# A change to a kernel

A Trainium2 kernel in raw Bass. Each change is traced through the code before it is run; then its result is given, and at the end why.

## The inputs

From the reference program:

~~~python
D_MODEL = 1024
BATCH = 1
SEQ = 256
DEPTH = 1
PLE_DIM = 256
D_CONF = D_MODEL // 2
D_SC = D_MODEL // 2
N_GROUPS_CONF = 8
N_GROUPS_SC = 8
CONF_KERNEL = 31
SC_KERNEL = 3
FFN_KERNEL = 3
D_FF = 2816
EPS = 1e-6
W_IN_COLS = 2 * D_CONF + 3 * D_SC + 2 * D_MODEL
HEAD_DIM = 64
SWA_Q_HEADS = 8
SWA_KV_HEADS = 2
SWA_GROUP = SWA_Q_HEADS // SWA_KV_HEADS
WINDOW = 128
DIFF_HEADS = 4
DIFF_V_DIM = 2 * HEAD_DIM
SWA_WIDTH = SWA_Q_HEADS * HEAD_DIM
DIFF_WIDTH = DIFF_HEADS * DIFF_V_DIM
MIX_WIDTH = SWA_WIDTH + DIFF_WIDTH
QA_COLS = SWA_Q_HEADS * HEAD_DIM
KA_COLS = SWA_KV_HEADS * HEAD_DIM
VA_COLS = SWA_KV_HEADS * HEAD_DIM
QB_COLS = DIFF_HEADS * 2 * HEAD_DIM
KB_COLS = DIFF_HEADS * 2 * HEAD_DIM
VB_COLS = DIFF_HEADS * DIFF_V_DIM
IN_COLS = QA_COLS + KA_COLS + VA_COLS + QB_COLS + KB_COLS + VB_COLS
Q_BLOCK = 128
D_FF_2 = 4 * D_MODEL
CONV_WIDTH = 3
_drawn_inputs = setup_inputs
def setup_inputs(seed=0):
    out = dict(first_inputs(seed))
    for name, value in second_inputs(seed + 1).items():
        if name != "x":
            out[name + "_2"] = value
    return out
def setup_inputs(seed=0):
    import zlib
    import numpy as np
    out = dict(_drawn_inputs(seed))
    spreads = {}
    factors = {'b_gate': 8.0,
     'ln_a_b': 4.768,
     'conv_f_b': 4.076,
     'g_ple': 5.335,
     'diff_lq1_2': 6.161,
     'diff_lk1_2': 5.218,
     'conv_b_2': 3.421,
     'diff_lq2_2': 64.0,
     'diff_lk2_2': 64.0}
    for name, (base, spread) in spreads.items():
        noise = np.random.default_rng([zlib.crc32(name.encode()), seed]).standard_normal(out[name].shape)
        drawn = base * np.exp(spread * noise) if base else spread * noise
        out[name] = __import__('jax').numpy.asarray(drawn.astype(out[name].dtype))
    for name, factor in factors.items():
        out[name] = (out[name] * factor).astype(out[name].dtype)
    return out
~~~

## The kernel

This version passes the check below. Parts that the changes do not touch are left out, as marked.

~~~python
import math
from contextlib import ExitStack
import numpy as np
import concourse.bass as bass
from concourse import mybir
P = 128
TOK = 256
D = 1024
DC = D // P
D_CONF = D_SC = 512
CK = D_CONF // P
TAPS_A, TAPS_B, TAPS_F = 31, 3, 3
# ... lines 13 to 17 left out
HD = 64
EPS = 1e-6
SWA_HEADS, DIFF_HEADS = 8, 4
LAMBDA_INIT = 0.8 - 0.6 * math.exp(-0.3 * 0)
# ... lines 22 to 59 left out
LATE_STEP = 16
OUT2_BEGUN = 4
OUT2_SIDE = (4, 5)
def make_steps():
    steps = [dict(unit=u if u < len(IN2_TILES) else None, copies=[], v_trans=None, pair=None,
                  score=None, trans=None, pv=None, y_sum=None, y_scale=None, y_chunks=[], out2=None)
# ... lines 66 to 75 left out
    for i in range(5):
        at = (7 if i == 0 else 7 + 2 * i) + 5
        steps[at]["y_sum"], steps[at + 1]["y_scale"] = i, i
        steps[at + 2]["y_chunks"] = [0, 1] if i == 0 else [3 + i]
        if i == 0:
            steps[at + 3]["y_chunks"] = [2, 3]
    there = 0
    for n, step in enumerate(steps):
        if 0 <= n - len(IN2_TILES) < OUT2_BEGUN:
            step["out2"] = (n - len(IN2_TILES), there)
        there += len(step["y_chunks"])
# ... lines 87 to 90 left out
for _step in STEPS:
    _tiles = [IN2_TILES[_step["unit"]]] if _step["unit"] is not None else []
    _y_tiles = [("y", _c) for _c in _step["y_chunks"][:1] if _c < LATE_Y]
    _v_tiles = [("v_T", _step["v_trans"])] if _step["v_trans"] is not None else []
# ... lines 95 to 98 left out
CHUNK0 = {}
_n = 0
for _name, _chunks in [("h_in", DC), ("s", CK), ("a", CK), ("mix", DC), ("f", FC), ("y", DC), ("f2", FC2)]:
    CHUNK0[_name] = _n
# ... lines 103 to 112 left out
ALL_ADDED = ("up", "gate")
SQ, ADD = {}, {}
for _name in NORMS:
    for _c in range(CK if _name == "ln" else DC):
        for _key in [("final", _c), ("final_g", _c)] if _name == "final" else [(_name, _c)]:
            SQ[_key] = len(SQ) + 1
            if _name != "up2" and 0 < _c < (CK if _name == "ln" else DC) - (_name not in ALL_ADDED):
                ADD[_key] = len(ADD) + 1
SQ_SRC0 = {"up": 0, "gate": DC, "final": 2 * DC, "up2": 3 * DC}
SCALES = {"in": 1, "up": 2, "gate": 3, "final": 4, "up2": 5}
SCALED0 = {"in": 0, "up": IN_DEFERRED, "gate": IN_DEFERRED + 2 * FC,
           "up2": IN_DEFERRED + 2 * FC + DC}
# ... lines 125 to 130 stand in the diff
assert sum(CONV_STEPS[:LN_MEAN]) >= 2 * TAPS_A
def on_pool(u):
    if UNIT0["in2"] <= u < UNIT0["up2"] + LEAD:
        return False
    if u < UNIT0["b_out"]:
        return 4 <= u and (u % 2 == 1 or u % RING == 0 and u > IN_DEFERRED)
    if u < UNIT0["up"]:
        return u % 2 == 1 and u not in (UNIT0["ple"] + 1, UNIT0["ple"] + 3)
    if UNIT0["gate"] + LEAD <= u < UNIT0["in2"] or u == UNIT0["down"] + LEAD:
        return False
    return u % RING == 3 and u != UNIT0["up"] + LEAD
VEC_COLS = [("g_mix", DC), ("b_gate", 2 * DC), ("conv_a_w", CK * TAPS_A), ("conv_a_b", CK),
            ("ln_a_g", CK), ("ln_a_b", CK), ("conv_b_w", CK * TAPS_B), ("g_ffn", DC),
            ("conv_f_w", FC * TAPS_F), ("conv_f_b", FC), ("g_ple", DC), ("g_final", DC),
            ("attn_pre_g_2", DC), ("swa_out_g_2", 4), ("diff_subln_g_2", 1), ("attn_post_g_2", DC),
# ... lines 146 to 165 left out
def tile_release():
    r = {}
    for i in range(CK):
        r[2 * i], r[2 * i + 1] = ("pad_ready", i + 1), ("sig_ready", i + 1)
        r[8 + 3 * i], r[9 + 3 * i] = ("sig_ready", CK + i + 1), ("sconv_step", 3 * i + 3)
        r[10 + 3 * i] = ("op_lo", CHUNK0["s"] + i + 1)
        r[TILE0["b_out"] + i] = ("mix_step", i + 1)
        r[TILE0["ple"] + i] = ("branch_ready", i + 1)
        r[TILE0["a_out"] + i] = ("op_lo", CHUNK0["mix"] + 2 * i + 2)
    for n in range(2 * DC):
        r[20 + n] = ("gates_ready", n + 1)
    for c in range(DC):
        r[TILE0["o"] + c] = ("sq_src", SQ_SRC0["up"] + c + 1)
        r[TILE0["down"] + c] = ("sq_src", SQ_SRC0["gate"] + c + 1)
        r[TILE0["gate"] + c] = ("sq_src", SQ_SRC0["final"] + c + 1)
        r[TILE0["out2"] + c] = ("branch_ready", 4 + c + 1)
    for j in range(FC):
        r[TILE0["up"] + 2 * j] = ("taps_done", 2 * j + 2)
        r[TILE0["up"] + 2 * j + 1] = ("src_ready", CHUNK0["f"] + j + 1)
# ... lines 185 to 191 stand in the diff
def build(nc, d):
    f32, f32r = mybir.dt.float32, mybir.dt.float32r
    ALU, ACT, AX = mybir.AluOpType, mybir.ActivationFunctionType, mybir.AxisListType
    ds = bass.ds
    with ExitStack() as ctx:
        sem = lambda name: ctx.enter_context(nc.semaphore(name))
        at = [(nc.sbuf_base + 31) // 32 * 32]
        def aligned(offset, size):
            step = 64 if size >= 1024 else 32
            return (offset + step - 1) // step * step
        def sb(name, shape, dt=f32, offset=None, past=0):
            size = 4 * math.prod(shape[1:])
            if offset is not None:
                return nc.alloc_sbuf_tensor_at(name, shape, dt, offset=offset)
            at[0] = aligned(at[0] - past, size) + past
            t = nc.alloc_sbuf_tensor_at(name, shape, dt, offset=at[0])
            at[0] += size
# ... lines 209 to 215 stand in the diff
        lexp = sb("lexp", [P, 2])
        neg_lam = sb("neg_lam", [P, 1])
        sinks = sb("sinks", [P, SWA_HEADS])
        mean_sq = sb("mean_sq", [P, 4])
        inv_ms = sb("inv_ms", [P, 2])
        rstd_in2 = sb("rstd_in2", [P, 2])
        rstd, post_rstd = sb("rstd", [P, 4]), sb("post_rstd", [P, 2])
        minus_half = sb("minus_half", [P, 8])
        o_ss = sb("o_ss", [P, 2, 2])
        o_ms, o_rstd = sb("o_ms", [P, 2]), sb("o_rstd", [P, 2])
        zeros, unused = ones_over[:, P + 1:P + 2], ones_over[:, P + 2:P + 3]
# ... lines 227 to 243 left out
        src = [sb(f"src{i}", [P, TOK]) for i in range(2)]
# ... lines 245 to 288 left out
        y_a, y_b = place("y_a", [P, 2, 512]), place("y_b", [P, 2, 512])
        y_hi, y_lo = place("y_hi", [P, DC, TOK], f32r), place("y_lo", [P, DC, TOK], f32r)
# ... lines 291 to 293 left out
        y_ss = place("y_ss", [P, 5, 2])
        y_ms, y_rstd = place("y_ms", [P, 5, 2]), place("y_rstd", [P, 5, 2])
        bank = [ctx.enter_context(nc.psum_tensor(f"bank{i}", [P, 512], f32)) for i in range(8)]
        stat, rbc = bank[4], bank[5]
        a_pad = [bank[6], bank[7], bank[4], bank[5]]
        a_value = [pad[:, TAPS_A - 1:TAPS_A - 1 + TOK] for pad in a_pad]
        late_y = [bank[6], bank[7]]
        score_ps, probT_ps, pv_ps = [bank[6], bank[7]], bank[4], bank[5]
        def y_tile(c):
            if c >= LATE_Y:
                return late_y[(c - LATE_Y) % 2][:, 0:TOK]
            half = c % 2 if c < 4 else 0
# ... lines 306 to 311 stand in the diff
            return bank[UP2_BANKS[0]][:, TOK:] if name == "up2" else stat
        def rbc_of(name):
            return bank[UP2_BANKS[1]][:, TOK:] if name == "up2" else rbc
        def ff_tile(name, n, turn):
            if name == "up2":
                return bank[UP2_BANKS[RING * (turn % 2) + n]][:, 0:TOK]
            return bank[slot(TILE0[name] + n)][:, 0:TOK]
        def in_tile(u):
            if u < IN_DEFERRED:
                return a_value[IN_VALUES.index(u)] if u in IN_VALUES else bank[IN_BANKS[u]][:, 0:TOK]
            return bank[slot(u)][:, 0:TOK]
        def s_tile(i):
# ... lines 324 to 344 left out
        src_ready = sem("src_ready")
        first_in, first_hi, first_lo = sem("first_in"), sem("first_hi"), sem("first_lo")
        op_hi, op_lo = sem("op_hi"), sem("op_lo")
# ... lines 348 to 361 left out
        gg_ready = sem("gg_ready")
# ... lines 363 to 397 left out
        y_ms_done, y_rstd_done, y_norm = sem("y_ms_done"), sem("y_rstd_done"), sem("y_norm")
        yT_done = sem("yT_done")
# ... lines 400 to 421 left out
        def _(sp):
            def load(name, i, wait, col=0):
                s, n = wait
                if n is not None:
# ... lines 426 to 481 left out
        def _(pool):
            nc.gpsimd.memset(minus_half[:], -0.5).then_inc(pool_const, 1)
            pool.wait_ge(pool_const, 1)
            def rest_of_unit(u, it=0, blocks=None):
                if u < N_UNITS and on_pool(u):
# ... lines 487 to 489 left out
                    nc.gpsimd.tensor_tensor(w_lo[s][:, cols], raw[s][:, cols],
                                            w_hi[s][:, cols].bitcast(f32), ALU.subtract
# ... lines 492 to 517 left out
            for u in range(1, UNIT0["b_out"] - 1):
# ... lines 519 to 521 left out
                if u in (24, 26):
                    c = u // 2 - 12
                    pool.wait_ge(p_hi_ready, c + 1)
                    nc.gpsimd.tensor_tensor(p_lo[:, c, :], p_raw[:, c, :],
                                            p_hi[:, c, :].bitcast(f32), ALU.subtract
# ... lines 527 to 567 left out
            nc.gpsimd.tensor_tensor(rstd_in2[:], rstd[:, 0:2], rstd[:, 2:4], ALU.mult
                                    ).then_inc(rstd_ready, 1)
            for n, step in enumerate(STEPS):
                if step["y_scale"] is not None:
                    i = step["y_scale"]
                    pool.wait_ge(y_ms_done, i + 1)
                    nc.gpsimd.tensor_tensor(y_rstd[:, i, :], y_ms[:, i, :], minus_half[:, 0:2],
                                            ALU.pow).then_inc(y_rstd_done, 1)
                if 0 < n <= len(IN2_TILES):
                    rest_of_unit(UNIT0["in2"] + n + LEAD)
                if 3 <= n < 3 + DC:
# ... lines 579 to 583 left out
                    nc.gpsimd.tensor_scalar(X[:, c, :], X[:, c, :], vcol("g_final", c), None,
                                            ALU.mult).then_inc(x_final, 1)
                    pool.wait_ge(x_final, 2 * c + 1)
                    nc.gpsimd.tensor_tensor(X[:, c, :], X[:, c, :], scales[:, 1, :], ALU.mult
# ... lines 588 to 618 left out
        def _(act):
            def round_unit(u, it=0, blocks=None):
# ... lines 621 to 627 left out
                nc.scalar.activation(hi_of(u)[:, cols], raw[s][:, cols], ACT.Copy).then_inc(hi_ready, 1)
# ... lines 629 to 631 left out
            def square(name, c, source, scale=1.0):
# ... lines 633 to 648 left out
                nc.scalar.activation(to, source, ACT.Square, scale=scale).then_inc(sq_ready, 1)
            def gained(name, c, gain):
                nc.scalar.activation((h2_hi if name in ("in", "in2") else h_hi)[:, c, :],
                                     X[:, c, :], ACT.Copy, scale=gain).then_inc(h_hi_ready, 1)
# ... lines 653 to 656 left out
            def keep_scales(name, parts=1):
                act.wait_ge(rbc_ready, NORM[name] + 1)
                nc.scalar.activation(scales[:, 0:parts, :].rearrange("p s t -> p (s t)"),
                                     rbc_of(name)[:, 0:parts * TOK], ACT.Copy).then_inc(scales_ready, 1)
            def round_chunk(n, hi):
                act.wait_ge(src_ready, n + 1)
                nc.scalar.activation(hi, src[n % 2][:], ACT.Copy).then_inc(op_hi, 1)
# ... lines 664 to 670 left out
            for c in range(DC):
                act.wait_ge(x_in[c // 2], 16)
                gained("in", c, g_first[:, c:c + 1])
                if c == 1:
                    act.wait_ge(first_in, 16)
                    nc.scalar.activation(w_hi[0][:, first_half(0)], raw[0][:, first_half(0)], ACT.Copy
                                         ).then_inc(first_hi, 1)
                if c == 3:
                    act.wait_ge(raw_in[0], 16)
                    nc.scalar.activation(w_hi[0][:, first_half(1)], raw[0][:, first_half(1)], ACT.Copy
# ... lines 681 to 693 left out
            def round_in(c):
                round_chunk(CHUNK0["h_in"] + c, h_hi[:, c, :])
# ... lines 696 to 712 left out
            def round_s(i):
                act.wait_ge(src_ready, CHUNK0["s"] + i + 1)
                nc.scalar.activation(s_hi[:, i, :], s_tile(i), ACT.Copy).then_inc(op_hi, 1)
            act.wait_ge(p_in, 16)
            for c in range(2):
                nc.scalar.activation(p_hi[:, c, :], p_raw[:, c, :], ACT.Copy
                                     ).then_inc(p_hi_ready, 1)
            for i in range(CK):
                for r in range(3):
# ... lines 722 to 725 left out
                    if r == 0:
                        act.wait_ge(unit_done, u + 1)
                        act.wait_ge(pad_ready, i + 1)
                        nc.scalar.activation(ev[i][:], in_tile(u), ACT.Copy
                                             ).then_inc(sig_ready, 1)
            act.wait_ge(vec_in, 16)
            for n in range(2 * DC):
# ... lines 733 to 742 left out
                nc.scalar.activation(g[:, c, :], in_tile(u), ACT.Sigmoid,
                                     bias=vcol("b_gate", b)).then_inc(gates_ready, 1)
            def keep_embedding(i):
                act.wait_ge(unit_done, UNIT0["ple"] + i + 1)
                nc.scalar.activation(branch[:, 2 * i:2 * i + 2, :].rearrange("p c t -> p (c t)"),
                                     bank[slot(TILE0["ple"] + i)][:], ACT.Copy
                                     ).then_inc(branch_ready, 1)
            def silu_sigmoid(c):
                act.wait_ge(ln_step, CK + c + 1)
                nc.scalar.activation(ev[c][:], conv[:, c, :], ACT.Sigmoid,
                                     bias=vcol("ln_a_b", c), scale=vcol("ln_a_g", c)
                                     ).then_inc(silu_ready, 1)
            def round_a(c):
                round_chunk(CHUNK0["a"] + c, a_hi[:, c, :])
# ... lines 757 to 765 left out
            round_a(2)
            ahead(UNIT0["b_out"] + 3)
            round_a(3)
            for i in range(4):
                ahead(UNIT0["ple"] + i)
                keep_embedding(i)
            for i in range(4):
                ahead(UNIT0["a_out"] + i)
                act.wait_ge(src_ready, CHUNK0["mix"] + 2 * i + 2)
                nc.scalar.activation(h2_hi[:, 2 * i:2 * i + 2, :].rearrange("p c t -> p (c t)"),
                                     bank[slot(TILE0["a_out"] + i)][:], ACT.Copy).then_inc(op_hi, 2)
            for c in range(DC):
# ... lines 778 to 784 stand in the diff
                nc.scalar.activation(ev[q][:], cg[q][:], ACT.Gelu_apprx_tanh).then_inc(gelu_ready, 1)
            def keep_x(b):
                act.wait_ge(xT_done, b + 1)
                for half in range(2):
                    nc.scalar.activation(X_tok[:, b, o_cols(half)], xT_ps[b][half][:], ACT.Copy
                                         ).then_inc(xT_kept, 1)
            def keep_branch_tok(b, half):
                act.wait_ge(branchT_done, b + 1)
                nc.scalar.activation(branch_tok[:, b, o_cols(half)], branch_ps[b][half][:], ACT.Copy,
                                     scale=post_rstd[:, b:b + 1]).then_inc(branchT_kept, 1)
            def feed_forward(name, it, value_conv, w, b, first=False, last_blocks=None, turn=0):
                base, n0 = UNIT0[name], FF_CHUNK0[name]
                per_pair = 2 if value_conv else 1
                for n in range(RING):
# ... lines 799 to 817 left out
                    if r == 0 or value_conv:
                        act.wait_ge(scaled, RING * it + (SCALED0[name] + n + 1))
                        col = per_pair * j + r
                        nc.scalar.activation((cg if r == 0 else cv)[q][:],
                                             ff_tile(name, n, turn), ACT.Identity,
                                             bias=vcol(b, col), scale=vcol(w, 3 * col + 2)
                                             ).then_inc(tap_ready, 1)
                    if r == 1 and not (first and q == 0):
                        round_hidden(n0, j - 1, 1 - q)
# ... lines 827 to 831 left out
            for n in range(DC):
# ... lines 833 to 835 left out
                if n == 0:
                    round_hidden(CHUNK0["f"], FC - 1, 1)
                ahead(UNIT0["down"] + 2 * n + 1)
                if n > 0:
                    gained_and_squared("gate", "gate", n - 1, vcol("g_ple", n - 1))
            gained_and_squared("gate", "gate", DC - 1, vcol("g_ple", DC - 1))
            def final_chunk(c):
                gained_and_squared("final", "in2", c, gg[:, c:c + 1])
                square("final_g", c, X[:, c, :], vcol("g_final", c))
            act.wait_ge(gg_ready, 1)
# ... lines 846 to 862 left out
            def copy_v(i):
# ... lines 864 to 866 left out
                nc.scalar.activation(to, bank[slot(IN2_TILE["v_T", i])][:, 0:TOK].rearrange(
                    "p (b n) -> p b n", b=2), ACT.Copy).then_inc(v_ready, 1)
# ... lines 869 to 873 left out
                                         accum_out=row_sum[:, m, b:b + 1]).then_inc(exp_done, 1)
            def copy_prob_T(m):
                act.wait_ge(trans_done, m + 1)
                if m >= 2:
                    act.wait_ge(pv_done, m - 1)
                nc.scalar.activation(prob_T[m % 2][:], probT_ps[:, 0:3 * P], ACT.Copy
                                     ).then_inc(probT_done, 1)
            def y_squares(i):
                act.wait_ge(y_done, 2 * (8 if i == 0 else 8 + 2 * i))
                for b in range(2):
                    part = y_a[:, b, :] if i == 0 else y_b[:, b, P * (i - 1):P * i]
                    if 2 * i + b:
# ... lines 886 to 894 stand in the diff
                    keep_scales("final", 2)
                    act.wait_ge(lam_step, 2)
                    nc.scalar.activation(lexp[:], lsum[:], ACT.Exp).then_inc(lam_exp, 1)
                if step["v_trans"] is not None:
                    copy_v(step["v_trans"])
                if step["trans"] is not None:
# ... lines 901 to 910 stand in the diff
                    ahead(UNIT0["in2"] + n)
            def keep_branch(name, norm, c, unit, gain):
                act.wait_ge(unit_done, unit + 1)
                source = out2_tile(c)
                square(norm, c, source)
                nc.scalar.activation(branch[:, c, :], source, ACT.Copy, scale=vcol(gain, c)
                                     ).then_inc(branch_ready, 1)
            for c in range(DC):
                u = UNIT0["out2"] + c
                if c > len(OUT2_SIDE):
                    ahead(u)
                if c == OUT2_BEGUN:
# ... lines 923 to 926 left out
            for c in range(DC):
                gained_and_squared("up2", "up2", c, vcol("ffn_pre_g_2", c))
# ... lines 929 to 935 left out
            def o_squares(half, b):
# ... lines 937 to 942 left out
                nc.scalar.activation(o_sq[:], o_tile(half, b)[:], ACT.Square, scale=D ** -0.5,
                                     accum_out=o_ss[:, b, half:half + 1]).then_inc(o_ss_done, 1)
            for r in range(32):
# ... lines 946 to 948 left out
                if r == 1:
                    round_hidden(CHUNK0["f2"], FC2 - 1, 1)
# ... lines 951 to 955 left out
        def _(dve):
            def rest_of_unit(u, it=0, blocks=None):
# ... lines 958 to 962 left out
                nc.vector.tensor_tensor(lo_of(u)[:, cols], raw[s][:, cols],
                                        hi_of(u)[:, cols].bitcast(f32), ALU.subtract
# ... lines 965 to 968 left out
            def gained_rest(name, c, gain):
                hi, lo = (h2_hi, h2_lo) if name in ("in", "in2") else (h_hi, h_lo)
                dve.wait_ge(h_hi_ready, DEFERRED0[name] + c + 1)
                nc.vector.scalar_tensor_tensor(lo[:, c, :], X[:, c, :], gain,
                                               hi[:, c, :].bitcast(f32), ALU.mult, ALU.subtract
# ... lines 974 to 982 left out
            def mean_square(name):
# ... lines 984 to 993 left out
                nc.vector.tensor_tensor(mean_sq[:, 2:4], stat[:, 2:4], inv_ms[:], ALU.mult
# ... lines 995 to 998 left out
            def scale_in(u):
# ... lines 1000 to 1002 left out
                nc.vector.tensor_tensor(in_tile(u), in_tile(u), scales[:, 0, :], ALU.mult
                                        ).then_inc(scaled, 1)
            def scale_tile(name, n, t, u, it=0, turn=0):
# ... lines 1006 to 1009 left out
                nc.vector.tensor_tensor(tile, tile, scales[:, 0, :], ALU.mult).then_inc(scaled, 1)
            def src_free(n):
                if n >= 2:
                    dve.wait_ge(op_lo, n - 1)
            def rest_of_chunk(n, hi, lo):
                dve.wait_ge(op_hi, n + 1)
                nc.vector.tensor_tensor(lo, src[n % 2][:], hi.bitcast(f32), ALU.subtract
                                        ).then_inc(op_lo, 1)
# ... lines 1018 to 1023 left out
            def rest_of_first(half, here, done):
                dve.wait_ge(*here)
                nc.vector.tensor_tensor(w_lo[0][:, first_half(half)], raw[0][:, first_half(half)],
                                        w_hi[0][:, first_half(half)].bitcast(f32), ALU.subtract
# ... lines 1028 to 1043 left out
            def conv_steps(first, last):
                for n in range(first, min(last, 2 * TAPS_A)):
                    pair, k = divmod(n, TAPS_A)
                    tap = TAPS_A - 1 if k == 0 else k - 1
                    for r in range(2):
                        i = 2 * pair + r
                        w = vcol("conv_a_w", i * TAPS_A + tap)
                        if k == 0:
                            dve.wait_ge(pad_ready, i + 1)
                            nc.vector.tensor_scalar(conv[:, i, :], a_pad[i][:, tap:tap + TOK],
                                                    w, vcol("conv_a_b", i), ALU.mult, ALU.add
                                                    ).then_inc(conv_step, 1)
                        else:
                            dve.wait_ge(conv_step, 2 * n + r - 1)
                            nc.vector.scalar_tensor_tensor(conv[:, i, :], a_pad[i][:, tap:tap + TOK],
                                                           w, conv[:, i, :], ALU.mult, ALU.add
# ... lines 1060 to 1067 left out
            def in_sources(first):
                for c in (first, first + 1):
                    n = CHUNK0["h_in"] + c
                    src_free(n)
                    nc.vector.scalar_tensor_tensor(src[n % 2][:], X[:, c, :], g_first[:, c:c + 1],
                                                   rbc[:, 0:TOK], ALU.mult, ALU.mult
                                                   ).then_inc(src_ready, 1)
            def in_rests(first):
                for c in (first, first + 1):
                    rest_of_chunk(CHUNK0["h_in"] + c, h_hi[:, c, :], h_lo[:, c, :])
            def pad_a(i):
                dve.wait_ge(sig_ready, i + 1)
                nc.vector.tensor_tensor(a_value[i], in_tile(2 * i), ev[i][:], ALU.mult
# ... lines 1081 to 1096 left out
            dve.wait_ge(src_ready, CHUNK0["h_in"] + DC)
# ... lines 1098 to 1106 left out
            def rest_s(i):
                dve.wait_ge(op_hi, CHUNK0["s"] + i + 1)
                nc.vector.tensor_tensor(s_lo[:, i, :], s_tile(i), s_hi[:, i, :].bitcast(f32),
                                        ALU.subtract).then_inc(op_lo, 1)
            for i in range(CK):
                for r in range(3):
                    u = 8 + 3 * i + r
                    ahead(u)
                    if r == 1:
                        dve.wait_ge(sig_ready, CK + i + 1)
                        dve.wait_ge(unit_done, u + 1)
                        nc.vector.tensor_tensor(cv_pad[:, i, TAPS_B - 1:], in_tile(u),
                                                ev[i][:], ALU.mult).then_inc(pad_ready, 1)
                    if r == 2:
                        dve.wait_ge(sconv_step, 3 * i + 3)
                        dve.wait_ge(unit_done, u + 1)
                        nc.vector.tensor_tensor(s_tile(i), s_tile(i), sconv[:, i % 2, :], ALU.mult
                                                ).then_inc(src_ready, 1)
# ... lines 1125 to 1127 left out
                    if r == 1:
                        sc = in_tile(u)
                        dve.wait_ge(pad_ready, CK + i + 1)
                        nc.vector.tensor_scalar(sc, cv_pad[:, i, 2:2 + TOK],
                                                vcol("conv_b_w", 3 * i + 2), None, ALU.mult
                                                ).then_inc(sconv_step, 1)
                        for tap in (0, 1):
                            dve.wait_ge(sconv_step, 3 * i + 1 + tap)
                            nc.vector.scalar_tensor_tensor(sc if tap == 0 else sconv[:, i % 2, :],
                                                           cv_pad[:, i, tap:tap + TOK],
                                                           vcol("conv_b_w", 3 * i + tap), sc,
                                                           ALU.mult, ALU.add).then_inc(sconv_step, 1)
# ... lines 1140 to 1144 left out
            def gate_branch(i):
                dve.wait_ge(unit_done, UNIT0["b_out"] + i + 1)
                dve.wait_ge(gates_ready, DC)
                nc.vector.tensor_tensor(mix[:, 2 * i:2 * i + 2, :],
                                        bank[slot(TILE0["b_out"] + i)][:],
                                        gate_b[:, 2 * i:2 * i + 2, :], ALU.mult
                                        ).then_inc(mix_step, 1)
            dve.wait_ge(mean_ready, 1)
            for c in range(CK):
                nc.vector.tensor_tensor(conv[:, c, :], conv[:, c, :], rbc[:, 0:TOK],
                                        ALU.subtract).then_inc(ln_step, 1)
# ... lines 1156 to 1161 left out
            def scale_chunk(c):
                nc.vector.tensor_tensor(conv[:, c, :], conv[:, c, :], rbc[:, 0:TOK], ALU.mult
                                        ).then_inc(ln_step, 1)
            def affine(c):
                dve.wait_ge(ln_step, CK + c + 1)
                nc.vector.tensor_scalar(tmp[c][:], conv[:, c, :], vcol("ln_a_g", c),
                                        vcol("ln_a_b", c), ALU.mult, ALU.add).then_inc(affine_done, 1)
            def silu_chunk(c):
                n = CHUNK0["a"] + c
                dve.wait_ge(silu_ready, c + 1)
                dve.wait_ge(affine_done, c + 1)
                src_free(n)
                nc.vector.tensor_tensor(src[n % 2][:], tmp[c][:], ev[c][:], ALU.mult
                                        ).then_inc(src_ready, 1)
            def rest_a(c):
                rest_of_chunk(CHUNK0["a"] + c, a_hi[:, c, :], a_lo[:, c, :])
# ... lines 1178 to 1187 left out
            affine(2)
            scale_chunk(3)
            silu_chunk(2)
            rest_a(1)
            affine(3)
            silu_chunk(3)
            rest_a(2)
            ahead(UNIT0["b_out"] + 3)
            rest_a(3)
            gate_branch(3)
            for i in range(4):
                ahead(UNIT0["ple"] + i)
# ... lines 1200 to 1205 stand in the diff
            dve.wait_ge(lam_step, 1)
            nc.vector.reduce_sum(lsum[:], lprod[:], axis=AX.X).then_inc(lam_step, 1)
            def pair_of(tile, i):
                return tile[:, 2 * i:2 * i + 2, :].rearrange("p c t -> p (c t)")
            def gated(i):
                dve.wait_ge(unit_done, UNIT0["a_out"] + i + 1)
                dve.wait_ge(gates_ready, 2 * DC)
                tile = bank[slot(TILE0["a_out"] + i)][:]
                nc.vector.tensor_tensor(tile, tile, pair_of(gate_a, i), ALU.mult).then_inc(mix_step, 1)
            def mixed(i):
                dve.wait_ge(mix_step, 4 + i + 1)
                tile = bank[slot(TILE0["a_out"] + i)][:]
                nc.vector.tensor_tensor(tile, tile, pair_of(mix, i), ALU.add).then_inc(src_ready, 2)
            def rest_mixed(i):
                dve.wait_ge(op_hi, CHUNK0["mix"] + 2 * i + 2)
                nc.vector.tensor_tensor(pair_of(h2_lo, i), bank[slot(TILE0["a_out"] + i)][:],
                                        pair_of(h2_hi, i).bitcast(f32), ALU.subtract
                                        ).then_inc(op_lo, 2)
# ... lines 1224 to 1231 left out
            def add_to_x(name, c, source, wait):
                dve.wait_ge(*wait)
                nc.vector.tensor_tensor(X[:, c, :], source, X[:, c, :], ALU.add
                                        ).then_inc(sq_src, 1)
            for c in range(DC):
# ... lines 1237 to 1240 left out
                if c > 0:
                    gained_rest("up", c - 1, vcol("g_ffn", c - 1))
            gained_rest("up", DC - 1, vcol("g_ffn", DC - 1))
            ahead(UNIT0["o"] + DC - 1)
            def rest_of_hidden(n0, j, q):
                dve.wait_ge(op_hi, j + (n0 + 1))
                nc.vector.tensor_tensor(f_lo[:, ds(j, 1), :], src[q][:],
                                        f_hi[:, ds(j, 1), :].bitcast(f32), ALU.subtract
                                        ).then_inc(op_lo, 1)
            def tap(name, k, tile, c, source, col, w):
# ... lines 1251 to 1254 left out
                nc.vector.scalar_tensor_tensor(c[:, k:TOK], source[:, 0:TOK - k],
                                               vcol(w, 3 * col + (2 - k)), c[:, k:TOK],
                                               ALU.mult, ALU.add).then_inc(taps_done, 1)
            def value_tap(name, k, j, q, w, turn):
                tap(name, k, 2 * j + 1, cv[q], ff_tile(name, 2 * q + 1, turn), 2 * j + 1, w)
            def multiply(name, j, q, value_conv):
# ... lines 1261 to 1267 left out
                dve.wait_ge(op_lo, j + (FF_CHUNK0[name] - 1))
                nc.vector.tensor_tensor(src[q][:], value, ev[q][:], ALU.mult
                                        ).then_inc(src_ready, 1)
            def feed_forward(name, it, value_conv, w, first=False, last_blocks=None, turn=0):
                base, t0, n0 = UNIT0[name], TILE0[name], FF_CHUNK0[name]
                per_pair = 2 if value_conv else 1
                for n in range(RING):
# ... lines 1275 to 1286 left out
                    if r == 0:
                        if begun and value_conv:
                            value_tap(name, 1, j - 1, 1 - q, w, turn_before)
                        if not first:
                            rest_of_hidden(n0, j - 2, q)
# ... lines 1292 to 1306 left out
            for c in range(DC):
                u = UNIT0["down"] + 2 * c
                if c == 0:
                    rest_of_hidden(CHUNK0["f"], FC - 2, 0)
                    multiply("up", FC - 1, 1, False)
                ahead(u)
                if c == 0:
                    rest_of_hidden(CHUNK0["f"], FC - 1, 1)
                ahead(u + 1)
                add_to_x("gate", c, bank[slot(TILE0["down"] + c)][:, 0:TOK], (unit_done, u + 2))
                if c > 0:
                    gained_rest("gate", c - 1, vcol("g_ple", c - 1))
            gained_rest("gate", DC - 1, vcol("g_ple", DC - 1))
            for c in range(DC + 1):
# ... lines 1321 to 1326 left out
                if c > 0:
                    tile = bank[slot(TILE0["gate"] + c - 1)][:, 0:TOK]
                    dve.wait_ge(pg_ready, c)
                    nc.vector.tensor_tensor(tile, tile, branch[:, c - 1, :], ALU.mult
                                            ).then_inc(res_step, 1)
                    add_to_x("final", c - 1, tile, (res_step, c))
                if c > 1:
                    gained_rest("in2", c - 2, gg[:, c - 2:c - 1])
                if 1 < c < DC - 1:
                    ahead(UNIT0["gate"] + c)
            gained_rest("in2", DC - 1, gg[:, DC - 1:DC])
            ahead(UNIT0["gate"] + DC - 1)
            def copy_out(tile, unit):
                kind, i = tile
                source = bank[slot(IN2_TILE[tile])]
                dve.wait_ge(unit_done, UNIT0["in2"] + unit + 1)
                dve.wait_ge(scales_ready, SCALES["final"])
                scale = HD ** -0.5 if kind[0] == "q" else 1.0
# ... lines 1345 to 1349 left out
                nc.vector.scalar_tensor_tensor(to, source[:, 0:TOK], scale, scales[:, 0, :],
                                               ALU.mult, ALU.mult).then_inc(copied, 1)
            def biased_max(m):
# ... lines 1353 to 1360 left out
                nc.vector.scalar_tensor_tensor(
# ... lines 1362 to 1364 left out
                    ALU.mult, ALU.add).then_inc(bias_done, 1)
# ... lines 1366 to 1369 left out
            def denominators(m):
# ... lines 1371 to 1377 left out
                nc.vector.tensor_scalar(rden[:, m, :], rden[:, m, :], neg_lam[:, 0:1], None,
                                        ALU.mult).then_inc(den_done, 1)
            def scaled_output(m):
# ... lines 1381 to 1383 left out
                for b in range(2):
                    if kind == "swa":
                        nc.vector.tensor_scalar(y_a[:, b, HD * h:HD * (h + 1)],
                                                pv_ps[:, HD * b:HD * (b + 1)],
                                                rden[:, m, b:b + 1], None, ALU.mult
                                                ).then_inc(y_done, 1)
                    else:
                        y, pv = y_b[:, b, P * h:P * (h + 1)], pv_ps[:, P * b:P * (b + 1)]
                        if part == 0:
                            nc.vector.tensor_scalar(y, pv, rden[:, m, b:b + 1], None, ALU.mult
                                                    ).then_inc(y_done, 1)
                        else:
                            dve.wait_ge(y_done, 2 * m)
                            nc.vector.scalar_tensor_tensor(y, pv, rden[:, m, b:b + 1], y, ALU.mult,
                                                           ALU.add).then_inc(y_done, 1)
            def y_mean_square(i):
# ... lines 1400 to 1423 stand in the diff
                if n == 0:
                    mean_square("final")
                if n < 3:
                    ahead(UNIT0["in2"] + n)
                if n == 4:
                    dve.wait_ge(lam_exp, 1)
                    nc.vector.scalar_tensor_tensor(neg_lam[:], lexp[:, 1:2], LAMBDA_INIT,
                                                   lexp[:, 0:1], ALU.subtract, ALU.subtract
# ... lines 1432 to 1458 stand in the diff
                    ahead(UNIT0["in2"] + n - 1)
            def scale_branch(c):
                nc.vector.tensor_tensor(tmp[c % 4][:], branch[:, c, :], rbc[:, 0:TOK], ALU.mult
                                        ).then_inc(res_step, 1)
            for c in range(1 + len(OUT2_SIDE), DC):
                ahead(UNIT0["out2"] + c)
            mean_square("post")
            dve.wait_ge(branch_ready, 4 + DC)
            dve.wait_ge(rbc_ready, NORM["post"] + 1)
            for c in range(DC):
                if c >= 4:
                    dve.wait_ge(sq_src, SQ_SRC0["up2"] + c - 3)
# ... lines 1471 to 1476 left out
                if c > 1:
                    gained_rest("up2", c - 2, vcol("ffn_pre_g_2", c - 2))
            for c in (DC - 2, DC - 1):
                gained_rest("up2", c, vcol("ffn_pre_g_2", c))
# ... lines 1481 to 1491 left out
            def with_gain(half, b):
                dve.wait_ge(o_ss_done, 2 * half + b + 1)
                nc.vector.tensor_tensor(o_gain[:, b, o_cols(half)], o_tile(half, b)[:],
                                        post_gain[:, o_cols(half)], ALU.mult).then_inc(o_gained, 1)
# ... lines 1496 to 1499 left out
            def add_result(b, half):
                dve.wait_ge(o_gained, 2 * half + b + 1)
                nc.vector.scalar_tensor_tensor(X_tok[:, b, o_cols(half)], o_gain[:, b, o_cols(half)],
                                               o_rstd[:, b:b + 1], X_tok[:, b, o_cols(half)],
                                               ALU.mult, ALU.add).then_inc(out_ready, 1)
# ... lines 1505 to 1510 left out
            for r in range(32):
                if r == 0:
                    value_tap("up2", 1, FC2 - 1, 1, "conv_w_2", 1)
                    rest_of_hidden(CHUNK0["f2"], FC2 - 2, 0)
# ... lines 1515 to 1519 left out
                if r == 2:
                    rest_of_hidden(CHUNK0["f2"], FC2 - 1, 1)
# ... lines 1522 to 1538 left out
        sems = dict(pad_ready=pad_ready, sig_ready=sig_ready, src_ready=src_ready,
                    mix_step=mix_step, branch_ready=branch_ready, gates_ready=gates_ready,
                    ms_ready=ms_ready, sq_src=sq_src, pg_ready=pg_ready, taps_done=taps_done, copied=copied,
                    v_ready=v_ready, sconv_step=sconv_step, op_lo=op_lo)
        @block.tensor
        def _(pe):
# ... lines 1545 to 1550 left out
            def products(ps, s, block0, ks, hi, lo, start, stop, ready=None, w=None):
                w_of = w or (w_hi[s], w_lo[s])
                for n, k in enumerate(ks):
                    if ready is not None:
# ... lines 1555 to 1562 left out
            def lagging(tiles, ks, hi, lo, hi_here, lo_here, start, stop):
                for k in list(ks) + [None]:
                    if k is not None:
# ... lines 1566 to 1570 left out
                    if k != ks[0]:
                        behind = ks[-1] if k is None else k - 1
                        pe.wait_ge(*lo_here(behind))
                        for ps, s in tiles:
                            last = nc.tensor.matmul(ps, w_hi[s][:, behind * P:(behind + 1) * P],
                                                    lo[:, behind, :], start=False,
                                                    stop=stop and k is None)
                            if stop and k is None:
                                last.then_inc(unit_done, 1)
            def chunk_rounded(name):
                return lambda k: (op_hi, CHUNK0[name] + k + 1)
            def deferred_rounded(name):
                return lambda k: (h_hi_ready, DEFERRED0[name] + k + 1)
            def chunk_ready(name):
                return lambda k: (op_lo, CHUNK0[name] + k + 1)
            def deferred_ready(name):
                return lambda k: (h_lo_ready, DEFERRED0[name] + k + 1)
            def mean_squares(name):
# ... lines 1589 to 1600 left out
                for n in range(len(parts)):
                    for b in range(2):
                        for k, part in enumerate(sums):
                            if part is last_sq and b == 0:
# ... lines 1605 to 1803 left out
            def transposes(m):
                pe.wait_ge(exp_done, 2 * (m + 1))
                source = pieces(m)
                if m >= 1:
                    pe.wait_ge(probT_done, m)
                for n in range(3):
                    last = nc.tensor.transpose(probT_ps[:, n * P:(n + 1) * P], source[:, n, :],
# ... lines 1811 to 1821 left out
                    pe.wait_ge(y_done, 2 * m)
                pt = prob_T[m % 2]
                nc.tensor.matmul(pv_ps[:, 0:width], pt[:, 0:P], v[:, 0, cols], start=True, stop=True)
                nc.tensor.matmul(pv_ps[:, width:2 * width], pt[:, P:2 * P], v[:, 0, cols],
                                 start=True, stop=False)
                nc.tensor.matmul(pv_ps[:, width:2 * width], pt[:, 2 * P:3 * P], v[:, 1, cols],
                                 start=False, stop=True).then_inc(pv_done, 1)
            def y_transposes(c):
                if ("y", c) in IN2_TILE:
                    bank_free(IN2_TILE["y", c])
                elif c < LATE_Y:
                    pass
# ... lines 1834 to 1840 stand in the diff
                    last = nc.tensor.transpose(y_tile(c)[:, b * P:(b + 1) * P], y, ident[:])
                last.then_inc(yT_done, 1)
            def out2_part(i, first, end):
                u, t = UNIT0["out2"] + i, TILE0["out2"] + i
                if first == 0:
                    unit_here(u)
                    if i == OUT2_SIDE[0]:
                        pe.wait_ge(probT_done, N_MAPS)
                    elif i == OUT2_SIDE[1]:
                        pe.wait_ge(y_done, 2 * N_MAPS)
                    else:
                        bank_free(t)
                last = products(out2_tile(i), slot(u), first, range(first, end), y_hi, y_lo,
# ... lines 1854 to 1856 left out
            for n, step in enumerate(STEPS):
                if n >= len(IN2_TILES) and step["out2"] is not None:
# ... lines 1859 to 1865 left out
                elif n > 1 and step["unit"] is not None:
                    project(step["unit"])
                if n != LATE_STEP:
                    for c in step["y_chunks"]:
                        y_transposes(c)
                if step["pv"] is not None:
                    value_product(step["pv"])
                if step["v_trans"] is not None:
                    transpose_v(step["v_trans"])
                if step["trans"] is not None:
                    transposes(step["trans"])
                if step["pair"] is not None:
                    score_pair(step["pair"])
                if n == LATE_STEP:
                    for c in step["y_chunks"]:
# ... lines 1881 to 1945 left out
            for half in range(2):
# ... lines 1947 to 1949 left out
                for r in range(by_unit):
                    u, end = UNIT0["down2"] + 16 * half + r, r == FC2 // 2 - 1
                    unit_here(u)
                    if half == 0:
                        for k in (2 * r, 2 * r + 1):
                            pe.wait_ge(*chunk_ready("f2")(k))
# ... lines 1956 to 1974 left out
def units_of(w, k_blocks, order=None):
    K, N = w.shape
    t = w.reshape(K // P, P, N // P, P).transpose(2, 0, 1, 3)
    if order is not None:
# ... lines 1979 to 2038 left out
~~~

## The check

Each version is built for the chip and then run in the instruction-level simulator with its race detector on. The run must end, and the outputs must be finite and agree with the reference within bounds. A version can fail by a data race, a semaphore race, a deadlock, NaN or inf, wrong values, a read of memory that it has not written, or a refusal by the build. The simulator fills memory that was never written with NaN and refuses most reads of bytes that still belong to an earlier tile. The race detector takes semaphore waits and drains, with what follows from them, as order. Queue order serves between TensorE's matmuls and transposes, except in the row-tile case below; on another engine it does not order a compute instruction's write after an earlier compute instruction's read, whatever the distance. It also counts as data races, when nothing orders them, two engines on one PSUM bank and 32-partition quadrant, reads included; two matmuls from different row tiles of one tiling mode into one bank and quadrant; and two Pool instructions in which different Q7 cores both read or both write the same 16 partitions, the cores being counted from each operand's start partition. A wait on an engine's compute instruction covers its earlier compute instructions. Most reads of SBUF or PSUM bytes last written under another tensor's name are refused, padding included.

## Change 1, to the kernel above

~~~diff
--- before.py
+++ after.py
@@ -125,6 +125,7 @@
 TAP0 = {"up": 0, "up2": FC}
 TAPS_DONE0 = {"up": 0, "up2": 2 * FC}
 GELU0 = {"up": 0, "up2": FC}
+SRC_BEFORE = {CHUNK0["f"]: CHUNK0["f"], CHUNK0["f2"]: CHUNK0["f2"] - DC}
 FF_CHUNK0 = {"up": CHUNK0["f"], "up2": CHUNK0["f2"]}
 CONV_STEPS = [0 if u < 8 else (2, 1, 2)[(u - 8) % 3] if u < 20 else 3 if u < LN_MEAN else 0
               for u in range(36)]
@@ -185,7 +186,7 @@
     for t in range(2 * FC2):
         r[TILE0["up2"] + t] = ("taps_done", TAPS_DONE0["up2"] + 2 * t + 2)
     for tile, t in IN2_TILE.items():
-        r[t] = ("src_ready", CHUNK0["y"] + tile[1] + (2 if tile[1] < 4 else 1)) if tile[0] == "y" else \
+        r[t] = ("op_lo", CHUNK0["y"] + tile[1] + (2 if tile[1] < 4 else 1)) if tile[0] == "y" else \
             ("v_ready", tile[1] + 1) if tile[0] == "v_T" else ("copied", COPIED[tile])
     return r
 RELEASE = tile_release()
@@ -209,7 +210,7 @@
             return t
         vec = sb("vec", [P, N_VEC])
         ident = sb("ident", [P, P])
-        gg = sb("gg", [P, DC])
+        gg, subln_gain = sb("gg", [P, DC]), sb("subln_gain", [P, 1])
         g_first = sb("g_first", [P, DC])
         ones_over = sb("ones_over", [P, P + 3])
         lsum = sb("lsum", [P, 2])
@@ -306,6 +307,8 @@
             return bank[IN2_TILE["y", c - half] % RING][:, half * TOK:(half + 1) * TOK]
         def vcol(name, i):
             return vec[:, ds(COL[name] + i, 1)]
+        def y_gain(c):
+            return vcol("swa_out_g_2", c) if c < 4 else subln_gain[:]
         xT_ps = [[bank[6], bank[7]], [bank[n] for n in UP2_BANKS[0:2]]]
         branch_ps = [[bank[n] for n in UP2_BANKS[4:6]], [bank[n] for n in UP2_BANKS[6:8]]]
         def stat_of(name):
@@ -778,7 +781,7 @@
                 ahead(UNIT0["o"] + c)
                 gained_and_squared("up", "up", c, vcol("g_ffn", c))
             def round_hidden(n0, j, q):
-                act.wait_ge(src_ready, j + (n0 + 1))
+                act.wait_ge(src_ready, j + (SRC_BEFORE[n0] + 1))
                 nc.scalar.activation(f_hi[:, ds(j, 1), :], src[q][:], ACT.Copy).then_inc(op_hi, 1)
             def gelu(name, j, q, per_pair):
                 act.wait_ge(taps_done, 2 * per_pair * j + (TAPS_DONE0[name] + 2))
@@ -886,9 +889,18 @@
                         act.wait_ge(y_ss_done, 2 * i + b)
                     nc.scalar.activation(y_sq[:, 0:part.shape[-1]], part, ACT.Square,
                                          accum_out=y_ss[:, i, b:b + 1]).then_inc(y_ss_done, 1)
+            def round_y(c):
+                act.wait_ge(yT_done, (c // 2 * 2 + 2) if c < 4 else c + 1)
+                nc.scalar.activation(y_hi[:, c, :], y_tile(c), ACT.Copy, scale=y_gain(c)).then_inc(op_hi, 1)
+            def y_scaled(i):
+                act.wait_ge(y_rstd_done, i + 1)
+                for b in range(2):
+                    y = y_b[:, b, P * (i - 1):P * i]
+                    nc.scalar.activation(y, y, ACT.Copy, scale=y_rstd[:, i, b:b + 1]).then_inc(y_norm, 1)
+            act.wait_ge(gg_ready, 2)
             for n, step in enumerate(STEPS):
                 for c in step["y_chunks"] if n != LATE_STEP else []:
-                    round_chunk(CHUNK0["y"] + c, y_hi[:, c, :])
+                    round_y(c)
                 if n < 3:
                     ahead(UNIT0["in2"] + n)
                 if n == 2:
@@ -901,10 +913,12 @@
                     copy_prob_T(step["trans"])
                 if 3 <= n < len(IN2_TILES) + len(OUT2_SIDE):
                     ahead(UNIT0["in2"] + n)
+                if step["y_scale"]:
+                    y_scaled(step["y_scale"])
                 if step["score"] is not None:
                     exps(step["score"])
                 for c in step["y_chunks"] if n == LATE_STEP else []:
-                    round_chunk(CHUNK0["y"] + c, y_hi[:, c, :])
+                    round_y(c)
                 if step["y_sum"] is not None:
                     y_squares(step["y_sum"])
                 if n == len(IN2_TILES) + len(OUT2_SIDE):
@@ -1200,6 +1214,8 @@
             nc.vector.tensor_tensor(gg[:], vec[:, COL["g_final"]:COL["g_final"] + DC],
                                     vec[:, COL["attn_pre_g_2"]:COL["attn_pre_g_2"] + DC], ALU.mult
                                     ).then_inc(gg_ready, 1)
+            nc.vector.tensor_scalar(subln_gain[:], vcol("diff_subln_g_2", 0), 1.0 - LAMBDA_INIT, None,
+                                    ALU.mult).then_inc(gg_ready, 1)
             dve.wait_ge(const_in, 32)
             nc.vector.tensor_tensor(lprod[:], lqk[:, 0:4:2, :], lqk[:, 1:4:2, :], ALU.mult
                                     ).then_inc(lam_step, 1)
@@ -1400,24 +1416,16 @@
                 dve.wait_ge(y_ss_done, 2 * (i + 1))
                 nc.vector.tensor_scalar(y_ms[:, i, :], y_ss[:, i, :], 1.0 / (512 if i == 0 else P),
                                         EPS, ALU.mult, ALU.add).then_inc(y_ms_done, 1)
-            def y_scaled(i):
-                dve.wait_ge(y_rstd_done, i + 1)
+            def swa_scaled():
+                dve.wait_ge(y_rstd_done, 1)
                 for b in range(2):
-                    y = y_a[:, b, :] if i == 0 else y_b[:, b, P * (i - 1):P * i]
-                    nc.vector.tensor_scalar(y, y, y_rstd[:, i, b:b + 1], None, ALU.mult
-                                            ).then_inc(y_norm, 1)
-            def y_gained(c):
-                n = CHUNK0["y"] + c
-                dve.wait_ge(yT_done, (c // 2 * 2 + 2) if c < 4 else c + 1)
-                src_free(n)
-                source = y_tile(c)
-                if c < 4:
-                    nc.vector.tensor_scalar(src[n % 2][:], source, vcol("swa_out_g_2", c), None,
-                                            ALU.mult).then_inc(src_ready, 1)
-                else:
-                    nc.vector.tensor_scalar(src[n % 2][:], source, vcol("diff_subln_g_2", 0),
-                                            1.0 - LAMBDA_INIT, ALU.mult, ALU.mult
-                                            ).then_inc(src_ready, 1)
+                    nc.vector.tensor_scalar(y_a[:, b, :], y_a[:, b, :], y_rstd[:, 0, b:b + 1], None,
+                                            ALU.mult).then_inc(y_norm, 1)
+            def rest_of_y(c):
+                dve.wait_ge(op_hi, CHUNK0["y"] + (c // 2 * 2 + 2 if c < 4 else c + 1))
+                nc.vector.scalar_tensor_tensor(y_lo[:, c, :], y_tile(c), y_gain(c),
+                                               y_hi[:, c, :].bitcast(f32), ALU.mult, ALU.subtract
+                                               ).then_inc(op_lo, 1)
             for n, step in enumerate(STEPS):
                 if step["y_scale"] is not None:
                     y_mean_square(step["y_scale"])
@@ -1432,27 +1440,19 @@
                                                    ).then_inc(lam_step, 1)
                 for tile, unit in step["copies"]:
                     copy_out(tile, unit)
-                if n != LATE_STEP:
-                    for c in step["y_chunks"]:
-                        y_gained(c)
                 if step["trans"] is not None:
                     denominators(step["trans"])
                 if step["pv"] is not None:
                     scaled_output(step["pv"])
-                if step["y_scale"] is not None and n >= LATE_STEP:
-                    y_scaled(step["y_scale"])
                 for c in step["y_chunks"] if n != LATE_STEP else []:
-                    rest_of_chunk(CHUNK0["y"] + c, y_hi[:, c, :], y_lo[:, c, :])
+                    rest_of_y(c)
                 if step["score"] is not None:
                     biased_max(step["score"])
                 if n == LATE_STEP:
                     for c in step["y_chunks"]:
-                        y_gained(c)
-                if n == LATE_STEP:
-                    for c in step["y_chunks"]:
-                        rest_of_chunk(CHUNK0["y"] + c, y_hi[:, c, :], y_lo[:, c, :])
-                if step["y_scale"] is not None and n < LATE_STEP:
-                    y_scaled(step["y_scale"])
+                        rest_of_y(c)
+                if step["y_scale"] == 0:
+                    swa_scaled()
                 if 3 <= n <= len(IN2_TILES) + 1:
                     ahead(UNIT0["in2"] + n)
                 if n == len(IN2_TILES) + 3:
@@ -1834,7 +1834,7 @@
                 elif c < LATE_Y + 2:
                     pe.wait_ge(bias_done, N_MAPS - 1 + c - LATE_Y)
                 else:
-                    pe.wait_ge(src_ready, CHUNK0["y"] + c - 1)
+                    pe.wait_ge(op_lo, CHUNK0["y"] + c - 1)
                 pe.wait_ge(y_norm, 2 if c < 4 else 2 * (c - 3) + 2)
                 for b in range(2):
                     y = (y_a if c < 4 else y_b)[:, b, (c % 4) * P:(c % 4 + 1) * P]
~~~

### Trace

1. Hunks in order.
 - `SRC_BEFORE` added: base counts of `src_ready` for f and f2.
 - `tile_release`: y tiles released by `op_lo`, not `src_ready`.
 - `subln_gain` [P,1] allocated next to `gg`.
 - `y_gain(c)`: `swa_out_g_2` column or `subln_gain`.
 - `round_hidden` waits on `SRC_BEFORE[n0]`.
 - ACT gets `round_y` (PSUM y tile to `y_hi`, `op_hi`), `y_scaled` (in place on `y_b`, `y_norm`) and `wait_ge(gg_ready, 2)`.
 - ACT step loop: `round_y` replaces `round_chunk`; `y_scaled` before `exps`.
 - DVE writes `subln_gain`, second `gg_ready` increment.
 - DVE: `swa_scaled` and `rest_of_y` replace `y_scaled`, `y_gained` and `rest_of_chunk`.
 - DVE step loop reordered.
 - PE: late y transposes wait on `op_lo`.

2. Does the `src_ready` arithmetic hold? The chunk list gives h_in 8, s 4, a 4, mix 8, f 22, y 8, f2. CHUNK0 values: f = 24, y = 46, f2 = 54. The removed `y_gained` made 8 increments, so the first f2 `multiply` now raises `src_ready` to 47. `round_hidden` with n0=54, j=0 waits 0 + (46 + 1) = 47; j=1 waits 48; the last, j=31, waits 78 (FC2 is 32 chunks of 4096). For f, n0=24 is unchanged. `up` releases stay within f's range; up2 releases use `taps_done`. The counts agree. Left-out lines may hold another later `src_ready` wait; none is printed.

3. Was the src buffer guarded by the lost waits? `multiply` waits `op_lo` at j + 53 for f2. At j=0 that is y chunk 6's rest, later than every f rest, so src is free. `op_lo` still gains one per y chunk. Closed.

4. Schedule from `make_steps`: i=0 sums at 12, scales at 13, chunks 0,1 at 14 and 2,3 at 15. i=1: 14, 15, chunk 4 at 16 (LATE_STEP). i=2: 16, 17, chunk 5 at 18. i=3: 18, 19, chunk 6 at 20. i=4: 20, 21, chunk 7 at 22.

5. `y_norm` now has two incrementing engines. Can ACT's pair for i=1 meet PE's wait for 2 before DVE's pair? ACT's `act.wait_ge(y_rstd_done, i + 1)` needs 2; Pool's second `pow` needs `y_ms_done` 2; DVE issues that at step 15, behind `swa_scaled` of step 13, and a wait on an engine's compute instruction covers its earlier compute instructions. So increments 3 and 4 always follow 1 and 2. Chunk 4 waits 4, chunk 7 waits 10, matching 2 + 2·4. No semaphore race.

6. ACT rewrites `y_b` in place after ACT's own `y_squares` read it. What orders the write after that read? `y_squares(i)` raises `y_ss_done` to 2(i+1); `y_mean_square` waits for exactly that, then `y_ms_done`, Pool, `y_rstd_done`, ACT. The DVE writes of `y_b` were waited for by `y_squares` through `y_done`: 20 for i=1, 32 for i=4. The transposes follow `y_norm`. The chain is complete.

7. `if step["y_scale"]:` is false for both None and 0, and DVE takes `== 0`. So i=0 runs only on DVE and i=1..4 only on ACT. No scaling is doubled or lost.

8. PSUM sharing. Chunks 0 and 1 are halves of one bank. `round_y(0)` waits `yT_done` 2, so PE has finished both halves. `rest_of_y(0)` waits `op_hi` 46 + 2, so ACT has finished reading both before DVE starts. Chunks 2,3 wait 4 and 50. Chunk 4 waits `yT_done` 5 and `op_hi` 51. The Trainium skill on PSUM counts reads against reads as a collision per bank and quadrant; these waits separate the engines. Release: y0 at `op_lo` 48, y2 at 50, y4 at 51, each after DVE's last read, hence after ACT's. `sems` contains `op_lo`.

9. Late banks 6 and 7: the third late chunk onward waits `op_lo` at 46 + c − 1, which is the rest of chunk c−2, the previous tenant of that bank. For c=7 that is 52, chunk 5. The first two still wait `bias_done`. The later reuse as `xT_ps` lies in left-out lines; PE's out2 products take the y halves through `op_lo` waits on the chunk side.

10. `subln_gain`: DVE writes it from `vec` right after the `gg` read of `vec`. ACT waits `gg_ready` 2 before the loop. DVE's own read in `rest_of_y(4)` follows `op_hi` 51, raised by ACT after that wait, so the same-engine read is ordered too. Earlier `gg_ready` 1 waits are met by `gg`, issued first on the same engine. The value is g·0.8, equal to the former product. `subln_gain` takes about 32 bytes of SBUF; the total cannot be formed.

11. Operands: `round_y` is an ACT Copy from PSUM with a [P,1] scale into SBUF f32r, the form `gained` uses. `rest_of_y` has one PSUM tensor and one SBUF tensor, within the VectorE limit of one PSUM tensor input.

12. Do the moved instructions cycle? Step 14: PE transposes 0,1 after `y_norm` 2 from DVE step 13; ACT rounds; DVE does denominators, output, then `rest_of_y`. ACT's `y_squares(1)` at 14 needs DVE's output of step 14, which precedes `rest_of_y`. Step 15: DVE begins with `y_mean_square(1)`, needing ACT's step 14; ACT `y_scaled(1)` then goes through Pool. Step 16: PE transposes chunk 4 after its `transposes`; ACT runs `exps`, then `round_y(4)`; DVE runs `biased_max`, then `rest_of_y(4)`. Step 18: chunk 5's `bias_done` comes from earlier work if LATE_Y is 5, a left-out constant. Steps 21 and 22: sum at 20, scale at 21, transpose 7 at 22. PE's y-tile releases always concern chunks of earlier steps. No cycle appears.

13. Does `y_hi`, now written without a DVE `src_ready`, land earlier on reused bytes? ACT's first write follows `yT_done` 2, which follows `y_norm` 2, covering all DVE work through step 13. Only DVE's step 14 copies lose coverage; the placement lines are left out, so nothing printed shows a clash.

14. Weighing: no printed fault. The riskiest new access is ACT's in-place scaling of `y_b`, closed by `act.wait_ge(y_rstd_done, i + 1)`. Residual risk is a left-out `src_ready` wait or an overlay under `y_hi`. The forecast is a pass.

Verdict before the run: it passes the check (chance of passing: 80 in 100).

### Result

The version passed the check. It also gave the right result on a Trainium2 chip.

## Why change 1 passed

A near version failed with a data race:

~~~text
PsumBankConflict: PSUM bank conflict (core 0): DVE READ(bank2) and the earlier Activation READ(bank2) both use PSUM bank 2, partitions 0-31, and nothing orders them: the earlier instruction is Activation instruction #390 and engine DVE is only synchronized with Activation instructions through #389.
Prior Instruction I-1725 : ACT Activation wait:S[yT_done]>=2 out=[dt.float32r@y_hi_151_set+256:[[2048, 128], [1, 256]]] in=[dt.float32@bank2_set+256:[[512, 128], [1, 256]], 0, dt.float32@vec_49_set+293:[[569, 128], [1, 1]], 0] func=ActivationFunctionType.Copy  update:S[op_hi]++1
[cut]
~~~

From that version to this one:

~~~diff
--- before.py
+++ after.py
@@ -1423,5 +1423,5 @@
                                             ALU.mult).then_inc(y_norm, 1)
             def rest_of_y(c):
-                dve.wait_ge(op_hi, CHUNK0["y"] + c + 1)
+                dve.wait_ge(op_hi, CHUNK0["y"] + (c // 2 * 2 + 2 if c < 4 else c + 1))
                 nc.vector.scalar_tensor_tensor(y_lo[:, c, :], y_tile(c), y_gain(c),
                                                y_hi[:, c, :].bitcast(f32), ALU.mult, ALU.subtract
~~~

The place most likely to break is the shared PSUM bank of y chunks 0 to 3. `y_tile` puts chunks 0 and 1 in two halves of one bank, and 2 and 3 likewise. Before the change only DVE read these tiles, through `y_gained`. Now ACT reads them in `round_y` and DVE reads them again in `rest_of_y`, so two engines share a bank and its quadrants. The check counts reads against reads there, and the PSUM page of the Trainium skill says the same of the chip.

The line that keeps it right is `dve.wait_ge(op_hi, CHUNK0["y"] + (c // 2 * 2 + 2 if c < 4 else c + 1))`. For c = 0 it waits for 46 + 2 = 48, so ACT has finished both halves before DVE reads either.

The near version waited for `CHUNK0["y"] + c + 1`, which is 47 for c = 0. That orders DVE only after ACT's first read. The message shows this: the prior ACT instruction reads `bank2_set+256`, the second half, writes `y_hi_151_set+256` and waits `S[yT_done]>=2`, so it is `round_y(1)`; DVE is synchronized only with the instruction before it. The DVE reader's own line is cut, but a wait for 47 reaches `round_y(0)` and no further, while `rest_of_y(1)` would wait for 48, so the reader is `rest_of_y(0)`.

The trace in hindsight. The forecast was right, and step 8 decided it: it named the read-against-read rule and the waits for 48 and 50. Step 13 is false where it says that `y_norm` 2 covers all DVE work through step 13: in that step `ahead(UNIT0["in2"] + n)` stands after `swa_scaled()`, and `IN_COLS` of 2304 makes 18 units, so the branch is taken. That work loses coverage along with the copies of step 14, and the pass shows no harm from it. Step 11 is loose: `gained` reads `X` in SBUF, and a printed ACT Copy from PSUM with a [P,1] scale is that of `keep_branch`. Steps 9, 12 and 13 rested on left-out lines: the reuse of banks 6 and 7 as `xT_ps`, the value of `LATE_Y`, and the placement of `y_hi`. Step 2 left open an unseen `src_ready` wait. The pass settles these for the simulator, and the right result on the chip speaks for that run.

To carry over. When a PSUM read moves to a second engine, check that each wait covers every access of the other engine to that bank and quadrant, including reads of the other half, not just the tile's own producer.
